# A change to a kernel

A Trainium2 kernel in raw Bass. Each change is traced through the code before it is run; then its result is given, and at the end why.

## The inputs

From the reference program:

~~~python
D_MODEL = 1024
BATCH = 1
SEQ = 512
DEPTH = 1
MEM_LEN = 256
HEAD_DIM = 64
N_DIFF_HEADS = 4
DIFF_V_DIM = 2 * HEAD_DIM
N_FOX_HEADS = 8
N_MEM_HEADS = 4
MEM_HEAD_DIM = D_MODEL // N_MEM_HEADS
D_FF = 4 * D_MODEL
N_BUCKETS = 32
MAX_DISTANCE = 128
Q_BLOCK = 128
EPS = 1e-6
DIFF_QK_W = N_DIFF_HEADS * 2 * HEAD_DIM
DIFF_V_W = N_DIFF_HEADS * DIFF_V_DIM
FOX_W = N_FOX_HEADS * HEAD_DIM
IN_SPLITS = [DIFF_QK_W, DIFF_QK_W, DIFF_V_W, FOX_W, FOX_W, FOX_W, N_FOX_HEADS, D_MODEL, D_MODEL]
IN_COLS = int(sum(IN_SPLITS))
IN_OFFSETS = [int(v) for v in np.cumsum(IN_SPLITS)[:-1]]
DEPTH_2 = 2
N_EVEN = (DEPTH_2 + 1) // 2
N_ODD = DEPTH_2 // 2
XA_HEADS = 4
XA_HEAD_DIM = D_MODEL // XA_HEADS
POOL_W = D_MODEL // 2
POOL_WINDOWS = (2, 4, 8, 16)
N_POOL_GROUPS = len(POOL_WINDOWS)
POOL_GROUP = POOL_W // N_POOL_GROUPS
CONV_W = D_MODEL // 2
CONV_K = 31
MLA_HEADS = 16
QK_NOPE = 64
QK_ROPE = 32
V_HEAD = 64
Q_LORA = 384
KV_LORA = 256
ROPE_THETA = 10000.0
D_FF_2 = 2816
def setup_inputs(seed=0):
    out = dict(first_inputs(seed))
    for name, value in second_inputs(seed + 1).items():
        if name != "x":
            out[name + "_2"] = value
    return out
def setup_inputs(seed=0):
    import zlib
    import numpy as np
    out = dict(_drawn_inputs(seed))
    spreads = {}
    factors = {'lambda_k1': 3.832,
     'lambda_q2': 4.063,
     'g_subln': 5.878,
     'g_mix': 3.012,
     'g_mem_q': 8.0,
     'g_mem_kv': 8.0,
     'g_mlp': 3.087,
     'norm_mix_g_2': 6.795,
     'norm_xa_g_2': 8.0,
     'norm_mem_g_2': 8.0,
     'norm_ffn_g_2': 5.169,
     'ffn_conv_b_2': 8.0,
     'pool_scale_2': 8.0,
     'conv_dw_b_2': 8.0,
     'conv_ln_g_2': 8.0,
     'conv_ln_b_2': 34.835,
     'mla_q_norm_g_2': 8.0,
     'mla_kv_norm_g_2': 8.0,
     'final_norm_g_2': 8.422}
    for name, (base, spread) in spreads.items():
        noise = np.random.default_rng([zlib.crc32(name.encode()), seed]).standard_normal(out[name].shape)
        drawn = base * np.exp(spread * noise) if base else spread * noise
        out[name] = __import__('jax').numpy.asarray(drawn.astype(out[name].dtype))
    for name, factor in factors.items():
        out[name] = (out[name] * factor).astype(out[name].dtype)
    return out
~~~

## The kernel

This version passes the check below. Parts that the changes do not touch are left out, as marked.

~~~python
from contextlib import ExitStack
import itertools
import numpy as np
import concourse.bass as bass
from concourse import mybir
ALU = mybir.AluOpType
ACT = mybir.ActivationFunctionType
F32 = mybir.dt.float32
FR = mybir.dt.float32r
BF16 = mybir.dt.bfloat16
I32 = mybir.dt.int32
AX_X = mybir.AxisListType.X
P = 128
T = 512
TT = T // P
D = 1024
KD = D // P
# ... lines 18 to 23 left out
DIFF_HEADS = 4
FOX_HEADS = 8
# ... lines 26 to 50 left out
        self.base = {}
    def add(self, name, who):
        self.base[name] = len(self.who)
# ... lines 54 to 64 left out
def attention_events(heads, lag, extra, after, fill, halves=()):
    ev = []
    n = heads * TT
    due = {}
    for step in range(n + lag + 8):
# ... lines 70 to 84 left out
        for kind in "VOMN":
            if not halves and (step, kind) in due and (kind in "VO" or "M" in extra):
                ev.append((kind, due[step, kind], 0))
        if lag <= step < n + lag:
            h, i = divmod(step - lag, TT)
            ev.append(("T", h, i))
            if i == TT - 1:
                for kind, wait in zip("VOPMN", after):
                    due[step + wait, kind] = h
        for kind, (part, apart) in itertools.product("VO", enumerate(halves)):
            if (step - apart, kind) in due:
                ev.append((kind, due[step - apart, kind], part))
    return ev
def pair_events(pairs, lag, extra, after, fill):
    ev = []
    n = pairs * TT
    due = {}
    for step in range(n + lag + 8):
        if step < n:
            p, i = divmod(step, TT)
            if "K" in extra and step == 0:
                ev.append(("K", 0, 0))
            ev.append(("S", p, i))
            if "K" in extra and p and i == 0:
# ... lines 109 to 121 stand in the diff
            if i == TT - 1:
                for kind, wait in zip("VOP", after):
                    due[step + wait, kind] = p
    return ev
def turned_groups(i):
    return 1 if i < 2 else 2
class Plan:
    def __init__(self):
        self.L = Ring()
        self.S = Ring()
# ... lines 132 to 136 left out
        self.events = {}
# ... lines 138 to 152 left out
def make_plan():
    p = Plan()
    L, S = p.L, p.S
# ... lines 156 to 178 left out
    def attention(name, heads, lag, score_who, per_score, t_who="a", v_who="v", v_groups=1, extra="",
                  after=(3, 3, 4, 3, 3), fills=(), halves=(), pairs=False):
        fill = {}
        for tag, _, _, _, places, per, _, steps, parts in fills:
            assert len(steps) == per * len(places) * parts
            for n, step in enumerate(steps):
                fill.setdefault(step, []).append((tag, *divmod(n, parts), parts))
        ev = pair_events(heads // 2, lag, extra, after, fill) if pairs else \
            attention_events(heads, lag, extra, after, fill, halves)
        at = {}
        for kind, h, i in ev:
            if kind == "S":
                at[kind, h, i] = len(S.who)
                S.who += [score_who] * per_score
            elif kind == "K":
                at[kind, h, i] = None
            elif kind == "M":
                at[kind, h, i] = len(S.who)
                S.who += ["a"]
            elif kind == "T":
                at[kind, h, i] = len(L.who)
                L.who += [t_who] * (turned_groups(i) if pairs else 1)
            elif kind == "V":
                at[kind, h, i] = len(L.who)
                L.who += [v_who] * v_groups
            elif kind == "G":
                tag, _, part, parts = h
                if part == parts - 1:
                    p.fill_pos.setdefault(tag, []).append(len(L.who))
                    L.who += [next(who for t, *_, who, _, _ in fills if t == tag)]
            elif kind in "OPN":
                at[kind, h, i] = at["V", h, i]
        p.events[name] = (ev, at)
        for tag, src, nk, width, places, per, _, _, parts in fills:
            p.block_base[tag] = len(p.blocks)
            for n, part in itertools.product(range(per * len(places)), range(parts)):
                at["G", (tag, n, part, parts), 0] = p.fill_pos[tag][n]
            for n, (r, c) in enumerate(places):
                p.blocks.append((src, nk, width, r, c))
                p.low_by.append("p")
                p.block_end.append(p.fill_pos[tag][per * n + per - 1] + 1)
    attention("diff", DIFF_HEADS, 2, "v", 2, extra="M", after=(1, 1, 0, 3, 4), fills=(
        ("qk_b", "w_in", 8, 256, [(0, c) for c in (1536, 1792, 2048, 2304)], 2, "v",
         [0, 0, 1, 2, 3, 3, 5, 6, 7, 7, 8, 8, 9, 10, 11, 11], 2),
        ("v_b", "w_in", 8, 256, [(0, c) for c in (2560, 2816)], 4, "a", [12, 13, 14, 15, 16, 17, 18, 19], 1)))
    attention("fox", FOX_HEADS, 2, "v", 2, extra="K", after=(1, 2, 2), pairs=True, fills=(
        ("gate_a", "w_in", 8, 256, [(0, 3080)], 2, "v", [0, 0, 1, 1], 2),
        ("proj_a", "w_diff_out", 4, 512, [(0, 0), (0, 512)], 4, "a", [2, 2, 3, 3, 3, 4, 4, 5], 1),
# ... lines 227 to 233 stand in the diff
        feat(f"xk{c}", wkv, "a", [0, 256, 512, 768], low_by="ppvv")
    def values(c, wkv, j):
        L.add(f"xv{c}{j}", "aa")
        p.halves(f"xv{c}{j}", wkv, D + 512 * j, 2, "p" if c == 1 else "v")
    def cross(c, wq, wkv, wo):
        if c != 1:
            keys(c, wkv)
            for j in (0, 1):
                values(c, wkv, j)
        norm({0: 1, 1: 5, 2: 8}[c])
        feat(f"xq{c}", wq, "v", [0, 256, 512, 768])
        attention(f"xa{c}", XA_HEADS, 3, "a", 1, after=(2, 2, 3, 3, 3), halves=(0, 2))
# ... lines 246 to 249 left out
        L.base[name] = len(L.who)
# ... lines 251 to 292 left out
    S.add("c_cols", "a")
    S.add("ckv", "a")
    for half in (0, 1):
        for j in (0, 1):
            L.add(f"uq{half}{j}", "a" * 3)
# ... lines 298 to 305 stand in the diff
    mlp("ffn1", FF2 // 256, [("ffn_w_up_2:1", FF2, "v"), ("ffn_w_up_2:1", 0, "v")], None, "ffn_w_down_2:1")
    S.add("out", "vvvv")
    return p
LAMBDA_INIT = 0.8 - 0.6 * 1.0
ROUND = 12582912.0
# ... lines 311 to 314 left out
def tap_order():
# ... lines 316 to 318 left out
    while any(left[q] < taps[q] for q in taps):
        some = [q for q in taps if left[q] < taps[q] and (q < 2 or len(order) >= 18) and last.get(q) != len(order) - 1]
        some = some or [q for q in taps if left[q] < taps[q] and (q < 2 or len(order) >= 18)]
        q = min(some, key=lambda q: (left[q], q))
        order.append((left[q], q, last.get(q)))
        last[q] = len(order) - 1
        left[q] += 1
    return order
# ... lines 327 to 334 stand in the diff
    return 8 * k - (8 if k > 3 else 0)
WHOLE = (1, 2, 5, 6, 8, 9)
def adds(k):
    return 7 if k in WHOLE else 6
def adds_base(k):
# ... lines 340 to 350 left out
    at, n = {}, 0
    for name, size in VECTORS:
        at[name] = n
        n += size // P
    return at, n
def build(nc, A, out):
    plan = make_plan()
    L, S = plan.L, plan.S
    COL, NCOL = vector_columns()
# ... lines 360 to 373 left out
    def weight(name):
        name, _, layer = name.partition(":")
        a = A[name]
        return a[int(layer or 0)] if len(a.shape) == 3 else a
    with ExitStack() as ctx:
# ... lines 379 to 383 left out
        A_hi, A_lo = sb("a_hi", [P, KD, T], FR), sb("a_lo", [P, KD, T], FR)
# ... lines 385 to 395 left out
        ident_bf, mask_bf = sb("ident_bf", [P, P], BF16), sb("mask_bf", [P, P], BF16)
# ... lines 397 to 401 left out
        mx, nm, ls, rl = small[:, 16:24], small[:, 24:32], small[:, 32:40], small[:, 40:48]
        warm = small[:, 48:59]
        eps96, kcol = small[:, 59:60], small[:, 60:64]
        qcol = cols[:, NCOL + 20:NCOL + 24]
        ck8 = sb("ck8", [P, TT * 8])[:, :]
        GKV = (COL["g_mem_kv"], COL["norm_mem_g_2"], COL["norm_mem_g_2"] + 8)
# ... lines 408 to 412 left out
        HALF = 13824
# ... lines 414 to 437 left out
        s_buf = ar(0, 4, T)
        def s_pair(i):
            o = P * i * (i + 1)
            return arena[:, o:o + 2 * P * (i + 1)].rearrange("p (e n) -> p e n", e=2)
# ... lines 442 to 453 left out
        def pt(h):
            return ar(2560 + 2048 * (h % 2), TT, T)
        R0 = 6656
        qa, ka, va = ar(R0, 4, T), ar(R0 + 2048, 4, T), ar(R0 + 4096, 4, T)
# ... lines 458 to 491 left out
        qh, vh, kh = ar(R0, 8, T), ar(10752, 4, T), ar(HALF, 8, T)
# ... lines 493 to 518 left out
        l_full, s_full = sem("l_full"), sem("s_full")
        l_free = {"v": sem("l_free_v"), "a": sem("l_free_a")}
        s_free = {"v": sem("s_free_v"), "a": sem("s_free_a")}
        n_sq, n_acc, n_rstd, n_hi, n_lo = (sem(s) for s in ("n_sq", "n_acc", "n_rstd", "n_hi", "n_lo"))
        setup_v, setup_a, v_step = sem("setup_v"), sem("setup_a"), sem("v_step")
        u_nm, u_exp, u_p = sem("neg_max_ready"), sem("exp_done"), sem("probs_ready")
        o_hi = sem("o_hi")
# ... lines 526 to 536 left out
        rope_k, rope_v, rope_q, kpe_put = sem("rope_k"), sem("rope_v"), sem("rope_q"), sem("kpe_put")
        n_vec_dmas = sum((COL[v] + n // P - 1) // P - COL[v] // P + 1 for v, n in VECTORS)
        def wait_group(e, ring, g, i=None, dg=0):
            e.wait_ge(l_full if ring is L else s_full, lin(lambda r: g + 1 + r * dg, i))
        def wait_read(e, ring, g, i=None, dg=0):
            free = l_free if ring is L else s_free
            who = ring.who[g if i is None else g + dg * (i if isinstance(i, int) else 1)]
            e.wait_ge(free[who], lin(lambda r: ring.done(g + r * dg)[1], i))
        def claim(e, ring, g, i=None, dg=0):
            if g >= 4:
                wait_read(e, ring, g - 4, i, dg)
# ... lines 548 to 553 left out
        def bank(ring, g):
            return (ps_l if ring is L else ps_s)[g % 4]
        def bank_pair(g):
            return ps_sums[:, g % 4:g % 4 + 2, :]
# ... lines 558 to 591 left out
        def pieces_for(b, c, j, k):
            order = piece_order(b)
            first, last = k * c + P * j, k * c + P * j + P - 1
# ... lines 595 to 605 left out
        def _(sp):
# ... lines 607 to 612 left out
            def load_block(b):
                src, nk, c, r0, c0 = plan.blocks[b]
                if b >= 2:
                    sp.wait_ge(w_hi_made, b - 1)
                    wait_low(sp, b - 2)
                w = weight(src)[r0:r0 + nk * P, c0:c0 + c].rearrange("(k p) c -> p k c", p=P)
                sp.dma_start(wview(w_raw, b % 2, nk, c), w).then_inc(w_loaded[b % 2], 16)
            def load_mem(c):
                m = A["mem"] if c == 0 else A["mem_2"]
                sp.dma_start(mem_st[c], m[0].rearrange("(t p) d -> p t d", p=P)).then_inc(ld_mem, 16)
# ... lines 623 to 625 left out
            for name, size in VECTORS:
# ... lines 627 to 629 left out
                while done < n:
                    m = min(n - done, P - (r + done) % P)
                    q = (r + done) % P
                    sp.dma_start(v_st[q:q + m, (r + done) // P, :], v[done:done + m, :]).then_inc(ld_vec, 16)
                    done += m
            sp.dma_start(once, once_d).then_inc(ld_once, 16)
            with nc.allow_non_contiguous_dma(reason="a few bytes of each"):
                sp.dma_start(rel, A["rel_bias"]).then_inc(ld_small, 16)
                for j, nme in enumerate(("lambda_q1", "lambda_k1", "lambda_q2", "lambda_k2")):
                    sp.dma_start(lams[:, j, :], A[nme].to_broadcast([P, 64])).then_inc(ld_small, 16)
                sp.dma_start(bf_col, A["b_forget"].rearrange("a h -> h a")).then_inc(ld_small, 16)
# ... lines 641 to 647 left out
            sp.wait_ge(setup_v, 3)
            wait_read(sp, S, S.base["table"])
            sp.dma_start(scratch, rrow).then_inc(ld_bias, 16)
            sp.wait_ge(ld_bias, 16)
            for h in range(DIFF_HEADS):
                sp.dma_start(bias_up[:, h, :], bass.AP(scratch.tensor, h * 640, [[1, P], [1, T]]))\
                    .then_inc(ld_bias, 16)
            load_range(4, BB["proj_b"] + 2)
            wait_group(sp, L, plan.events["fox"][1]["V", FOX_HEADS // 2 - 1, 0])
            load_mem(0)
            load_range(BB["proj_b"] + 2, BB["mlp"] + 3)
            wait_group(sp, L, L.base["mlp"])
            sp.dma_start(pool_wt, A["pool_w_2"][0].rearrange("g p d -> p g d")).then_inc(ld_pw, 16)
            load_mem(1)
            load_range(BB["mlp"] + 3, BB["xo1"] + 2)
# ... lines 663 to 669 stand in the diff
            sp.dma_start(g_row, A["final_norm_g_2"].rearrange("(a d) -> a d", a=1).to_broadcast([P, D])).then_inc(ld_gf, 16)
            load_range(BB["ffn1"] + 4, NB)
            o_d = out[0].rearrange("(t p) d -> p t d", p=P)
            for t in range(TT):
                for half in (0, 1):
                    o = slice(T * half, T * half + T)
                    wait_read(sp, *out_group(t, half))
                    sp.dma_start(o_d[:, t, o], o_st[:, t, o]).then_inc(st_out, 16)
            sp.wait_ge(st_out, 16 * 8)
        @block.gpsimd
        def _(pool):
# ... lines 681 to 700 left out
        def _(pe):
# ... lines 702 to 860 left out
            def flip():
                g = S.base["flip"]
                pe.wait_ge(ld_bias, 16 * 5)
                for h in range(DIFF_HEADS):
                    claim(pe, S, g + h)
                    pe.matmul(bank(S, g + h)[:, :], once[:, 0:P], bias_up[:, h, :], start=True, stop=True)\
                        .then_inc(s_full, 1)
# ... lines 868 to 882 left out
            ins.then_inc(s_full, 1)
# ... lines 884 to 891 left out
            ins.then_inc(s_full, 1)
            def attention(name, score, values, before=None, turned=None, subln=None, fills={}):
                ev, at = plan.events[name]
                for kind, h, i in ev:
                    g = at[kind, h, i]
                    if kind == "G":
                        fills[h[0]](g, *h[1:])
                    if kind == "S":
                        score(g, h, i)
                    if kind == "T":
                        turned(g, h, i)
                    if kind == "V":
                        values(g, h, i)
                    if kind == "M":
                        subln(g, h)
            def causal_turn(ubase, buf):
                def turned(g, h, i):
                    claim(pe, L, g)
                    u = TT * h + i
                    pe.wait_ge(u_p, ubase + u + 1)
                    for k in range(i + 1):
# ... lines 913 to 918 stand in the diff
                        j = e if turned_groups(i) == 2 else 0
                        if j == e:
                            claim(pe, L, g + j)
                        pe.wait_ge(u_p, ubase + 2 * (TT * p + i) + e + 1)
                        o = (e - j) * (i + 1)
                        for k in range(i + 1):
                            ins = turn(bank(L, g + j)[:, (o + k) * P:(o + k + 1) * P], s_pair(i)[:, e, k * P:(k + 1) * P])
                        if e or j + 1 < turned_groups(i):
                            ins.then_inc(l_full, 1)
                return turned
            def pair_values(name, vt):
                at = plan.events[name][1]
                def values(g, p, _):
                    claim(pe, L, g)
                    wait_read(pe, L, at["T", p, TT - 1] + 1)
                    for k in range(TT):
                        for e in (0, 1):
                            ins = pe.matmul(bank(L, g)[64 * e:64 * e + 64, k * P:T], vt(2 * p + e, k), pt_row(e, k),
# ... lines 937 to 949 stand in the diff
                    wait_read(pe, L, L.base["qk_a"] + 7)
                    wait_read(pe, S, S.base["flip"] + 3)
                n = P * (i + 1)
                for s in (0, 1):
                    claim(pe, S, g + s)
                    r = slice(64 * s, 64 * s + 64)
                    pe.matmul(bank(S, g + s)[:, 0:n], qa[r, h, i * P:(i + 1) * P], ka[r, h, 0:n],
                              start=True, stop=True).then_inc(s_full, 1)
            def diff_subln(g, h):
                claim(pe, S, g)
                pe.wait_ge(sub_sq, h + 1)
                pe.matmul(bank(S, g)[:, :], ones[:, :], nck[:, h % 2, :], start=True, stop=True)\
                    .then_inc(s_full, 1)
            def feat_fill(name, nk, c, xs, first=None):
                per, at = c // P, {}
                def group(g, n, part, parts):
                    if n == part == 0 and first:
                        first()
                    j = n // per
                    at[j] = feat(plan.block_base[name] + j, g - n % per, nk, c, xs, only=n % per, at=at.get(j),
                                 ks=range(nk * part // parts, nk * (part + 1) // parts))
                return group
            def tok_fill(name):
# ... lines 973 to 981 stand in the diff
                    claim(pe, S, g + e)
                    pe.matmul(bank(S, g + e)[:, 0:n], q, k[:, 0:n] if n < T else k, start=True, stop=False)
                for e in (0, 1):
                    pe.matmul(bank(S, g + e)[:, i * P:n], ident_bf[:, :], mask_bf[:, :], start=False, stop=True)\
                        .then_inc(s_full, 1)
            def fox_score(g, p, i):
# ... lines 988 to 990 left out
                masked_scores(g, i, [(qb[64 * e:64 * e + 64, p, i * P:(i + 1) * P], kb[64 * e:64 * e + 64, p, :])
                                     for e in (0, 1)])
            attention("fox", fox_score,
                      pair_values("fox", lambda h, k: vb[:, k, h * 64:(h + 1) * 64]),
                      turned=pair_turn("fox", U["fox"]),
                      fills={"proj_a": feat_fill("proj_a", 4, 512, xb, lambda: pe.wait_ge(sub_lo, DIFF_HEADS)),
# ... lines 997 to 999 left out
            stage("proj_b", xb, nk=4, c=512, nb=2,
                  ready=lambda k: wait_read(pe, L, plan.events["fox"][1]["V", k, 0]))
            def mem_turn(c, qs=range(4)):
                pe.wait_ge(mem_sc, 2 * (c + 1))
                for q in qs:
# ... lines 1005 to 1010 left out
                    ins.then_inc(l_full, 1)
# ... lines 1012 to 1021 left out
            def cross(c, k_norm):
# ... lines 1023 to 1028 left out
                def score(g, h, i):
                    claim(pe, S, g)
                    if i == 0:
                        wait_read(pe, L, L.base[f"xq{c}"] + 2 * h + 1)
                    for d in (0, 1):
                        ins = pe.matmul(bank(S, g)[:, 0:MEM], qT[:, 2 * h + d, i * P:(i + 1) * P],
                                        kT[:, 2 * h + d, :], start=d == 0, stop=d == 1)
                    ins.then_inc(s_full, 1)
                def turned(g, h, i):
# ... lines 1038 to 1043 left out
                def values(g, h, d):
                    wait_read(pe, L, at["T", h, TT - 1])
                    claim(pe, L, g)
                    for m in range(MT):
                        ins = pe.matmul(bank(L, g)[:, :], vM[:, m, h * 256 + d * P:h * 256 + (d + 1) * P],
                                        ptx(h)[:, m, :], start=m == 0, stop=m == MT - 1)
                    ins.then_inc(l_full, 1)
# ... lines 1051 to 1054 left out
            def mlp(name, nf, n_up, k_norm, lo_base):
# ... lines 1056 to 1087 left out
                pairs = (nf - 1) // 2
# ... lines 1089 to 1166 left out
            def latent_sums():
# ... lines 1168 to 1174 left out
                ins.then_inc(s_full, 1)
                claim(pe, S, g + 1)
                pe.matmul(bank(S, g + 1)[:, :], ones[:, :], cacc[:, 1, :], start=True, stop=True).then_inc(s_full, 1)
            def queries(half, j):
# ... lines 1179 to 1181 left out
                for q in range(3):
# ... lines 1183 to 1188 left out
                    ins.then_inc(l_full, 1)
            for half in (0, 1):
# ... lines 1191 to 1198 left out
                for q in range(4):
                    claim(pe, L, g + q)
                    for k in (0, 1):
                        xh, xl = latent_operand(3 + k)
                        o = slice(P * q, P * q + P)
                        ins = mm3(bank(L, g + q)[:, :], h[:, k, o], l[:, k, o], xh, xl, k == 0, k == 1)
                    ins.then_inc(l_full, 1)
                for t in range(TT):
                    claim(pe, L, g + 4 + t)
                    for k in (0, 1):
                        xh, xl = latent_operand(3 + k)
                        q = slice(t * P, (t + 1) * P)
                        ins = mm3(bank(L, g + 4 + t)[:, :], h[:, k, 512:1024], l[:, k, 512:1024], xh[:, q], xl[:, q],
# ... lines 1212 to 1230 stand in the diff
            mem_turn(2, (2, 3))
            stage("mla_o++", xa, nb=1)
            cross(2, 8)
            mlp("ffn1", FF2 // 256, 2, 9, UPB["ffn1"])
        @block.scalar
        def _(act):
            def hi(b, i=None, db=0):
# ... lines 1238 to 1243 left out
                act.activation(w_hi[:, b % 2, 0:size], w_raw[:, b % 2, 0:size], ACT.Copy).then_inc(w_hi_made, 1)
            def block_copies(name, nb, per, dst, cols=T):
                g, b = L.base[name], plan.block_base[name]
                for j in range(nb):
                    for q in range(per):
                        wait_group(act, L, g + per * j + q)
                        act.activation(dst(per * j + q), bank(L, g + per * j + q)[:, 0:cols], ACT.Copy)\
                            .then_inc(l_free["a"], 1)
# ... lines 1252 to 1255 left out
            def square(k, n, g_x, ring=L):
# ... lines 1257 to 1263 left out
                scale = cols[:, COL["g_final"] + n:COL["g_final"] + n + 1] if k == 4 else 1.0
                act.activation(sq[:, n % 2, :], x[:, n, :], ACT.Square, scale=scale).then_inc(done, 1)
            def z_hi(k, n, g_x):
                wait_read(act, L, g_x + n)
                act.activation(z_of(k)[0][:, n, :], x[:, n, :], ACT.Copy, scale=gain(k, n)).then_inc(n_hi, 1)
# ... lines 1269 to 1326 left out
            def values_out(g, v, n, c=256):
                wait_group(act, L, g)
                blk, t = divmod(n, TT)
                act.activation(v[:, t, c * blk:c * blk + c], bank(L, g)[:, 0:c], ACT.Copy,
                               scale=rcol[:, t:t + 1]).then_inc(l_free["a"], 1)
# ... lines 1332 to 1341 left out
            def copies_of_turned(name, copy_tiles):
                def t(g, h, i):
                    wait_group(act, L, g)
                    u = plan.events[name][1]
                    if h >= 2:
                        act.wait_ge(l_full, u["V", h - 2, 1 if name[0] == "x" else 0] + 1)
                    copy_tiles(g, h, i)
                return t
            def causal_copy(g, h, i):
                tiles = bank(L, g)[:, 0:(i + 1) * P].rearrange("p (k q) -> p k q", q=P)
                act.activation(pt(h)[:, 0:i + 1, i * P:(i + 1) * P], tiles, ACT.Copy).then_inc(l_free["a"], 1)
            def pair_copies(name):
                at = plan.events[name][1]
                def t(g, p, i):
                    if p:
                        wait_group(act, L, at["V", p - 1, 0])
                    n = (i + 1) * P
                    for j in range(turned_groups(i)):
                        wait_group(act, L, g + j)
                        if turned_groups(i) == 2:
                            dst, tiles = pt_tiles(i)[:, j], bank(L, g + j)[:, 0:n].rearrange("p (k q) -> p k q", q=P)
                        else:
                            dst = pt_tiles(i)
                            tiles = bank(L, g)[:, 0:2 * n].rearrange("p (e k q) -> p e k q", e=2, q=P)
                        act.activation(dst, tiles, ACT.Copy).then_inc(l_free["a"], 1)
                return t
# ... lines 1368 to 1383 left out
            ev, at = plan.events["diff"]
            copy_turned = copies_of_turned("diff", causal_copy)
            for kind, h, i in ev:
                g = at[kind, h, i]
                if kind == "S":
                    n = P * (i + 1)
                    for s in (0, 1):
# ... lines 1391 to 1393 left out
                        act.activation(b_, b_, ACT.Exp, bias=nm[:, u % 8:u % 8 + 1], scale=0.125,
                                       accum_out=ls[:, u % 8:u % 8 + 1]).then_inc(u_exp, 1)
# ... lines 1396 to 1436 left out
            ev, at = plan.events["fox"]
            copy_turned = pair_copies("fox")
            filled, gated = 0, 0
            for kind, h, i in ev:
# ... lines 1441 to 1443 left out
                if kind == "S":
                    n = TT * h + i
                    act.wait_ge(u_nm, NM["fox"] + n + 1)
                    for e in (0, 1):
                        u = 2 * n + e
                        act.activation(s_pair(i)[:, e, :], s_pair(i)[:, e, :], ACT.Exp, bias=nm[:, u % 8:u % 8 + 1],
                                       scale=0.125, accum_out=ls[:, u % 8:u % 8 + 1]).then_inc(u_exp, 1)
# ... lines 1451 to 1502 left out
            def cross(c, k_norm, after):
# ... lines 1504 to 1514 left out
                for kind, h, i in ev:
                    g = at[kind, h, i]
                    if kind == "S":
# ... lines 1518 to 1521 left out
                        act.activation(p_x[:, i, :], bank(S, g)[:, 0:MEM], ACT.Exp, bias=nm[:, u % 8:u % 8 + 1],
                                       scale=1 / 16, accum_out=ls[:, u % 8:u % 8 + 1]).then_inc(s_free["a"], 1)
# ... lines 1524 to 1558 left out
            def mlp(k_norm):
# ... lines 1560 to 1564 left out
                pairs = (nf - 1) // 2
# ... lines 1566 to 1638 left out
            for q in range(4):
                wait_group(act, L, L.base["pool_w"] + q)
                act.activation(A_hi[:, 4 + q, :], bank(L, L.base["pool_w"] + q)[:, :], ACT.Copy,
                               scale=cols[:, COL["pool_scale_2"] + q:COL["pool_scale_2"] + q + 1]).then_inc(ya_hi, 1)
# ... lines 1643 to 1656 left out
            for q in range(4):
                act.wait_ge(ln_y, q + 1)
                act.activation(ly[:, q, :], cvt[:, q, :], ACT.Silu,
                               bias=cols[:, COL["conv_ln_b_2"] + q:COL["conv_ln_b_2"] + q + 1]).then_inc(ln_s, 1)
# ... lines 1661 to 1682 left out
            def latent_rstd():
# ... lines 1684 to 1690 left out
                act.activation(crst, crst, ACT.Exp, scale=-0.5).then_inc(c_rs, 1)
                act.activation(qcol, qcol, ACT.Exp, scale=-0.5).then_inc(c_rs, 1)
                act.activation(kcol, kcol, ACT.Exp, scale=-0.5).then_inc(c_rs, 1)
# ... lines 1694 to 1705 left out
            for half in (0, 1):
                for j in (0, 1):
                    g = L.base[f"uq{half}{j}"]
                    for q in range(2):
# ... lines 1710 to 1712 left out
                        ins.then_inc(l_free["a"], 1)
                    wait_group(act, L, g + 2)
                    act.activation(rsh[:, 2 * j, :], bank(L, g + 2)[:, :], ACT.Copy).then_inc(l_free["a"], 1)
# ... lines 1716 to 1718 left out
                for j in (0, 1):
# ... lines 1720 to 1722 left out
                    ins.then_inc(rope_q, 1)
                if not half:
                    act.wait_ge(rope_k, 1)
                    act.wait_ge(c_lo, 5)
                    act.activation(kh[64:96, :, :], kpe[64:96, :].unsqueeze(1).broadcast_to((32, 8, T)), ACT.Copy)\
                        .then_inc(kpe_put, 1)
                    act.wait_ge(c_rs, 3)
                g = L.base[f"uk{half}"]
                for t in range(TT):
                    wait_group(act, L, g + 4 + t)
                    act.activation(vh[:, t, :], bank(L, g + 4 + t)[:, :], ACT.Copy, scale=kcol[:, t:t + 1])\
                        .then_inc(l_free["a"], 1)
# ... lines 1735 to 1757 stand in the diff
            ffn("ffn1", 9, 10)
            act.preload_act_table_set("natural_log_exp_and_others")
            for t in range(TT):
                for half in (0, 1):
                    n = 2 * t + half
                    ring, g = out_group(t, half)
                    wait_group(act, ring, g)
                    act.activation(o_sq[:, n, :], bank(ring, g)[:, :], ACT.Square, scale=1 / 32,
                                   accum_out=ls[:, n:n + 1]).then_inc(o_ss, 1)
                act.wait_ge(o_ss, 2 * t + 2)
                act.wait_ge(o_eps, t + 1)
                act.activation(rcol[:, t:t + 1], ls[:, n:n + 1], ACT.Ln, bias=rl[:, t:t + 1]).then_inc(o_ln, 1)
                act.wait_ge(o_ln, t + 1)
                act.activation(rcol[:, t:t + 1], rcol[:, t:t + 1], ACT.Exp, scale=-0.5).then_inc(o_rs, 1)
        @block.vector
        def _(dve):
            steps = [0]
            def step(ins):
                steps[0] += 1
                ins.then_inc(v_step, 1)
                return steps[0]
# ... lines 1779 to 1797 left out
            def z_low(k, n):
                hi_t, lo_t = z_of(k)
# ... lines 1800 to 1895 left out
            ev, at = plan.events["diff"]
# ... lines 1897 to 1962 left out
            def walk(name, heads, scores, exp_done, buf, width, values, filled=None):
                ev, at = plan.events[name]
                seen, normed = 0, 0
                for kind, h, i in ev:
                    g = at[kind, h, i]
                    upto = normed
                    if kind == "S":
                        scores(g, h, i)
                        upto = seen
                        seen += 1
                        if seen == heads * TT:
                            upto = seen
                    done = kind == "G" and ring_who(g) == "v" and h[2] == h[3] - 1
                    if done:
                        upto = seen
                    while normed < upto:
                        plain_norm(name, exp_done, buf, width, *divmod(normed, TT))
                        normed += 1
                    if done:
                        filled(g, *h[0:2])
                    if kind == "P":
                        values(g, h, i)
# ... lines 1985 to 1992 left out
            def walk_pairs(name, pairs, scores, exp_done, values, filled=None):
                ev, at = plan.events[name]
                seen, normed = 0, 0
                for kind, p, i in ev:
                    g = at[kind, p, i]
                    upto = normed
                    if kind == "S":
                        scores(g, p, i)
                        upto = seen
                        seen += 1
                        if seen == pairs * TT:
                            upto = seen
                    done = kind == "G" and ring_who(g) == "v" and p[2] == p[3] - 1
                    if done:
                        upto = seen
                    while normed < upto:
                        pair_norm(exp_done, *divmod(normed, TT))
                        normed += 1
                    if done:
                        filled(g, *p[0:2])
                    if kind == "P":
                        values(g, p)
            at_fox = plan.events["fox"][1]
            def fox_scores(g, p, i):
# ... lines 2017 to 2021 left out
                if p:
                    wait_group(dve, L, at_fox["T", p - 1, i] + turned_groups(i) - 1)
                rows = nck_first if p and i == 0 else nck
                for e in (0, 1):
                    wait_group(dve, S, g + e)
                    c = 8 * i + 2 * p + e
                    dve.scalar_tensor_tensor(out=s_pair(i)[:, e, :], in0=bank(S, g + e)[:, 0:n],
                                             scalar=ck8[:, c:c + 1], in1=rows[:, e, 0:n],
                                             op0=ALU.add, op1=ALU.add).then_inc(s_free["v"], 1)
                wait_read(dve, S, g + 1)
# ... lines 2032 to 2037 stand in the diff
                    dve.wait_ge(o_hi, OH[name] + p + 1)
                    dve.tensor_tensor(lo_t[:, first + p, :], bank(L, g)[:, :], hi_t[:, first + p, :].bitcast(F32),
                                      ALU.subtract).then_inc(l_free["v"], 1)
                return values
# ... lines 2042 to 2049 left out
            walk_pairs("fox", FOX_HEADS // 2, fox_scores, lambda p, i: dve.wait_ge(u_exp, 32 + 2 * (TT * p + i) + 2),
# ... lines 2051 to 2056 left out
            for n in range(KD):
# ... lines 2058 to 2060 left out
                dve.scalar_tensor_tensor(out=s_buf[:, n % 4, :], in0=gate(n), scalar=1.0, in1=bank(L, g)[:, :],
                                         op0=ALU.add, op1=ALU.mult).then_inc(l_free["v"], 1)
# ... lines 2063 to 2097 left out
            def residual(g, k, fill=iter(()), quick=False, between=None, behind=None):
                g0 = g
                def add(n):
                    g = g0 + n
                    if between:
                        name, turned = between
# ... lines 2104 to 2129 left out
            def cross(c, k_norm, after):
# ... lines 2131 to 2140 left out
                def scores(g, h, i):
                    u = TT * h + i
                    wait_group(dve, S, g)
                    step(dve.reduce_max(mx[:, u % 8:u % 8 + 1], bank(S, g)[:, 0:MEM], AX_X))
                    sync()
                    dve.tensor_scalar(nm[:, u % 8:u % 8 + 1], mx[:, u % 8:u % 8 + 1], -1 / 16, None, ALU.mult)\
                        .then_inc(u_nm, 1)
                def values(g, h, d):
                    wait_group(dve, L, g)
                    dve.wait_ge(o_hi, OH[name] + 2 * h + d + 1)
                    dve.tensor_tensor(A_lo[:, 2 * h + d, :], bank(L, g)[:, :],
                                      A_hi[:, 2 * h + d, :].bitcast(F32), ALU.subtract).then_inc(l_free["v"], 1)
# ... lines 2153 to 2156 left out
            def mlp():
# ... lines 2158 to 2175 left out
                pairs = (nf - 1) // 2
# ... lines 2177 to 2387 left out
            def latent_low(n):
                dve.wait_ge(c_hi, n + 1)
                hi_t, lo_t = latent_operand(n)
# ... lines 2391 to 2414 left out
            dve.tensor_tensor(kpe[kr, :], bank(L, g)[0:32, :], rst[0:32, :], ALU.mult).then_inc(l_free["v"], 1)
# ... lines 2416 to 2430 left out
            for half in (0, 1):
                for j in (0, 1):
                    wait_read(dve, L, L.base[f"uq{half}{j}"] + 2)
                    dve.wait_ge(rope_v, 2 * half + j)
                    v, turned = rsh[:, 2 * j, :], rsh[:, 2 * j + 1, :]
                    turn_half(v, turned, slice(0, P))
                    dve.tensor_tensor(v, v, turned, ALU.add).then_inc(rope_v, 1)
                g = L.base[f"uk{half}"]
                dve.wait_ge(c_rs, 1)
                for q in range(4):
                    wait_group(dve, L, g + q)
                    for e in (0, 1):
                        o = slice(64 * e, 64 * e + 64)
                        ins = dve.tensor_tensor(kh[0:64, 2 * q + e, :], bank(L, g + q)[o, :], crst[o, :], ALU.mult)
                    ins.then_inc(l_free["v"], 1)
# ... lines 2446 to 2460 stand in the diff
            dve.wait_ge(ld_gf, 16)
            for t in range(TT):
                dve.wait_ge(o_ss, 2 * t + 1)
                dve.tensor_scalar(rl[:, t:t + 1], ls[:, 2 * t:2 * t + 1], EPS, None, ALU.add).then_inc(o_eps, 1)
                dve.wait_ge(o_rs, t + 1)
                for half in (0, 1):
                    ring, g = out_group(t, half)
                    wait_group(dve, ring, g)
                    o = slice(T * half, T * half + T)
# ... lines 2470 to 2504 left out
~~~

## The check

Each version is built for the chip and then run in the instruction-level simulator with its race detector on. The run must end, and the outputs must be finite and agree with the reference within bounds. A version can fail by a data race, a semaphore race, a deadlock, NaN or inf, wrong values, a read of memory that it has not written, or a refusal by the build. The simulator fills memory that was never written with NaN and refuses most reads of bytes that still belong to an earlier tile.

## Change 1, to the kernel above

~~~diff
--- before.py
+++ after.py
@@ -109,13 +109,13 @@
                 ev.append(("K", p, 0))
             if "K" in extra and i == 1 and p + 1 < pairs:
                 ev.append(("K", p + 1, 1))
-        if (step, "P") in due:
-            ev.append(("P", due[step, "P"], 0))
+        for kind in "OP":
+            if (step, kind) in due:
+                ev.append((kind, due[step, kind], 0))
         for item in fill.get(step, ()):
             ev.append(("G", item, 0))
-        for kind in "VO":
-            if (step, kind) in due:
-                ev.append((kind, due[step, kind], 0))
+        if (step, "V") in due:
+            ev.append(("V", due[step, "V"], 0))
         if lag <= step < n + lag:
             p, i = divmod(step - lag, TT)
             ev.append(("T", p, i))
@@ -227,7 +227,7 @@
         ("gate_a+", "w_in", 8, 256, [(0, 3080 + c) for c in (256, 512, 768)], 2, "v",
          [5, 6, 6, 7, 7, 7, 8, 8, 9, 9, 10, 10], 2),
         ("gate_b", "w_in", 8, 256, [(0, 4104 + c) for c in (0, 256, 512, 768)], 2, "v",
-         [11, 11, 11, 12, 12, 13, 13, 14, 14, 15, 15, 15, 16, 16, 17, 17], 2)))
+         [11, 11, 12, 12, 13, 13, 14, 14, 15, 15, 15, 16, 16, 17, 18, 18], 2)))
     feat("proj_b", "w_fox_out", "v", [0, 512], nk=4, width=512)
     feat_around("w_o", "w_o", [0, 256, 512, 768], "memT0")
     def keys(c, wkv):
@@ -298,8 +298,7 @@
             p.weights(f"uq{half}{j}", "mla_w_uq_2", 3, 384, [(0, 768 * half + 384 * j)], 3)
         L.add(f"uk{half}", "v" * 4 + "a" * 4)
         p.weights(f"uk{half}", "mla_w_ukv_2", 2, 1024, [(0, 1024 * half)], 8)
-        attention(f"mla{half}", 8, 2, "a", 2, after=(1, 2, 2), pairs=True)
-        assert p.events[f"mla{half}"][1]["S", 0, 0] % 2 == 0
+        attention(f"mla{half}", 8, 3, "a", 1)
     feat_around("mla_o", "mla_w_o_2", [0, 256, 512, 768], "memT2")
     cross(2, "xa_wq_2:1", "xa_wkv_2:1", "xa_wo_2:1")
     norm(9)
@@ -327,8 +326,8 @@
 TAP_ORDER = tap_order()
 TAPS = len(TAP_ORDER)
 U = {"diff": 0, "fox": 16, "xa0": 48, "xa1": 64, "mla0": 80, "mla1": 112, "xa2": 144}
-NM = {"diff": 0, "fox": 32, "xa0": 48, "xa1": 64, "mla0": 80, "mla1": 96, "xa2": 112}
-OH = {"diff": 0, "fox": 4, "xa0": 8, "xa1": 16, "mla0": 24, "mla1": 28, "xa2": 32}
+NM = {"diff": 0, "fox": 32, "xa0": 48, "xa1": 64, "mla0": 80, "mla1": 112, "xa2": 144}
+OH = {"diff": 0, "fox": 4, "xa0": 8, "xa1": 16, "mla0": 24, "mla1": 32, "xa2": 40}
 UPB = {"mlp": 0, "ffn0": 32, "ffn1": 54}
 CB = {"ffn0": 0, "ffn1": 22}
 def n_base(k):
@@ -663,7 +662,7 @@
             wait_group(sp, L, plan.events["xa1"][1]["V", XA_HEADS - 1, 1])
             sp.dma_start(posi, A["positions_2"].to_broadcast([P, T])).then_inc(ld_pos, 16)
             load_range(BB["xo1"] + 2, BB["mla_o"] + 2)
-            wait_group(sp, L, plan.events["mla1"][1]["V", 3, 0])
+            wait_group(sp, L, plan.events["mla1"][1]["V", 7, 0])
             load_mem(2)
             load_range(BB["mla_o"] + 2, BB["ffn1"] + 4)
             wait_group(sp, L, L.base["ffn1"])
@@ -913,6 +912,16 @@
                         ins = turn(bank(L, g)[:, k * P:(k + 1) * P], buf(h, i)[:, k * P:(k + 1) * P])
                     ins.then_inc(l_full, 1)
                 return turned
+            def causal_values(name, rows, vt):
+                at = plan.events[name][1]
+                def values(g, h, _):
+                    claim(pe, L, g)
+                    wait_read(pe, L, at["T", h, TT - 1])
+                    for k in range(TT):
+                        ins = pe.matmul(bank(L, g)[rows(h), k * P:T], vt(h, k), pt(h)[:, k, k * P:T],
+                                        start=k == 0, stop=k == TT - 1)
+                    ins.then_inc(l_full, 1)
+                return values
             def pair_turn(name, ubase):
                 def turned(g, p, i):
                     for e in (0, 1):
@@ -937,13 +946,6 @@
                                             start=k == 0, stop=k == TT - 1)
                     ins.then_inc(l_full, 1)
                 return values
-            def diff_values(g, h, _):
-                claim(pe, L, g)
-                wait_read(pe, L, plan.events["diff"][1]["T", h, TT - 1])
-                for k in range(TT):
-                    ins = pe.matmul(bank(L, g)[:, k * P:T], va[:, k, h * P:(h + 1) * P], pt(h)[:, k, k * P:T],
-                                    start=k == 0, stop=k == TT - 1)
-                ins.then_inc(l_full, 1)
             def diff_score(g, h, i):
                 if h == 0 and i == 0:
                     wait_read(pe, L, L.base["v_a"] + 3)
@@ -973,9 +975,16 @@
                 def group(g, n, part, parts):
                     tok(plan.block_base[name] + n // TT, g - n % TT, 8, 256, xa, (n % TT,))
                 return group
-            attention("diff", diff_score, diff_values,
+            attention("diff", diff_score, causal_values("diff", lambda h: slice(0, P), lambda h, k: va[:, k, h * P:(h + 1) * P]),
                       turned=causal_turn(U["diff"], lambda h, i: s_diff(i, 0)), subln=diff_subln,
                       fills={"qk_b": feat_fill("qk_b", 8, 256, xa), "v_b": tok_fill("v_b")})
+            def masked_score(g, i, pairs):
+                n = P * (i + 1)
+                claim(pe, S, g)
+                for j, (q, k) in enumerate(pairs):
+                    pe.matmul(bank(S, g)[:, 0:n], q, k[:, 0:n] if n < T else k, start=j == 0, stop=False)
+                pe.matmul(bank(S, g)[:, i * P:n], ident_bf[:, :], mask_bf[:, :], start=False, stop=True)\
+                    .then_inc(s_full, 1)
             def masked_scores(g, i, both):
                 n = P * (i + 1)
                 for e, (q, k) in enumerate(both):
@@ -1212,19 +1221,20 @@
                                   k == 0, k == 1, swap=True)
                     ins.then_inc(l_full, 1)
                 at = plan.events[f"mla{half}"][1]
-                def score(g, p, i, half=half):
+                def score(g, h, i, half=half):
                     if i == 0:
-                        pe.wait_ge(rope_q, 2 * half + p // 2 + 1)
+                        pe.wait_ge(rope_q, 2 * half + h // 4 + 1)
                         pe.wait_ge(kpe_put, 1)
-                        wait_read(pe, L, L.base[f"uk{half}"] + p)
-                    if p == 0 and i == 0:
+                        wait_read(pe, L, L.base[f"uk{half}"] + h // 2)
+                    if h == 0 and i == 0:
                         wait_read(pe, L, L.base[f"uk{half}"] + 7)
-                    masked_scores(g, i, [(qh[0:96, 2 * p + e, i * P:(i + 1) * P], kh[0:96, 2 * p + e, :])
-                                         for e in (0, 1)])
-                attention(f"mla{half}", score, pair_values(f"mla{half}", lambda h, k: vh[:, k, h * 64:(h + 1) * 64]),
-                          turned=pair_turn(f"mla{half}", U[f"mla{half}"]))
+                    masked_score(g, i, [(qh[0:96, h, i * P:(i + 1) * P], kh[0:96, h, :])])
+                attention(f"mla{half}", score,
+                          causal_values(f"mla{half}", lambda h: slice(64 * (h % 2), 64 * (h % 2) + 64),
+                                        lambda h, k: vh[:, k, h * 64:(h + 1) * 64]),
+                          turned=causal_turn(U[f"mla{half}"], lambda h, i: s_buf[:, i, :]))
             def mo_ready(k):
-                wait_read(pe, L, plan.events[f"mla{k // 4}"][1]["V", k % 4, 0])
+                wait_read(pe, L, plan.events[f"mla{k // 4}"][1]["V", 2 * (k % 4) + 1, 0])
             stage("mla_o", xa, nb=2, ready=mo_ready)
             mem_turn(2, (0, 1))
             stage("mla_o+", xa, nb=1)
@@ -1735,23 +1745,23 @@
                 hi(plan.block_base[f"uk{half}"] + 2)
                 name = f"mla{half}"
                 ev, at = plan.events[name]
-                copy_turned = pair_copies(name)
-                for kind, p, i in ev:
-                    g = at[kind, p, i]
+                copy_turned = copies_of_turned(name, causal_copy)
+                for kind, h, i in ev:
+                    g = at[kind, h, i]
+                    n = P * (i + 1)
                     if kind == "S":
-                        act.wait_ge(u_nm, NM[name] + TT * p + i + 1)
-                        if p:
-                            wait_group(act, L, at["T", p - 1, i] + turned_groups(i) - 1)
-                        for e in (0, 1):
-                            u = 2 * (TT * p + i) + e
-                            act.activation(s_pair(i)[:, e, :], bank(S, g + e)[:, 0:P * (i + 1)], ACT.Exp,
-                                           bias=nm[:, u % 8:u % 8 + 1], scale=qcol[:, i:i + 1],
-                                           accum_out=ls[:, u % 8:u % 8 + 1]).then_inc(s_free["a"], 1)
+                        u = TT * h + i
+                        act.wait_ge(u_nm, NM[name] + u + 1)
+                        if u >= 4:
+                            wait_group(act, L, at["T", h - 1, i])
+                        act.activation(s_buf[:, i, 0:n], bank(S, g)[:, 0:n], ACT.Exp, bias=nm[:, u % 8:u % 8 + 1],
+                                       scale=qcol[:, i:i + 1], accum_out=ls[:, u % 8:u % 8 + 1]).then_inc(s_free["a"], 1)
                     if kind == "T":
-                        copy_turned(g, p, i)
+                        copy_turned(g, h, i)
                     if kind == "O":
+                        r = slice(64 * (h % 2), 64 * (h % 2) + 64)
                         wait_group(act, L, g)
-                        act.activation(A_hi[:, 4 * half + p, :], bank(L, g)[:, :], ACT.Copy).then_inc(o_hi, 1)
+                        act.activation(A_hi[r, 4 * half + h // 2, :], bank(L, g)[r, :], ACT.Copy).then_inc(o_hi, 1)
             mem_rstd(2)
             squares_and_z("mla_o", 4, 8, lambda ns: mem_parts(2, ns))
             cross(2, 8, 9)
@@ -2032,6 +2042,14 @@
                 step(dve.reduce_max(mx[:, a:a + 2], s_pair(i), AX_X))
                 sync()
                 dve.tensor_scalar(nm[:, a:a + 2], mx[:, a:a + 2], -0.125, None, ALU.mult).then_inc(u_nm, 1)
+            def half_values(name, hi_t, lo_t, first=0):
+                def values(g, h, _):
+                    r = slice(64 * (h % 2), 64 * (h % 2) + 64)
+                    wait_group(dve, L, g)
+                    dve.wait_ge(o_hi, OH[name] + h + 1)
+                    n = first + h // 2
+                    dve.tensor_tensor(lo_t[r, n, :], bank(L, g)[r, :], hi_t[r, n, :].bitcast(F32), ALU.subtract).then_inc(l_free["v"], 1)
+                return values
             def pair_values(name, hi_t, lo_t, first=0):
                 def values(g, p):
                     wait_group(dve, L, g)
@@ -2446,15 +2464,15 @@
                 dve.wait_ge(c_rs, 3)
                 name = f"mla{half}"
                 at = plan.events[name][1]
-                def scores(g, p, i):
-                    a = 2 * (TT * p + i) % 8
-                    wait_group(dve, S, g + 1)
-                    step(dve.reduce_max(mx[:, a:a + 2], bank_pair(g)[:, :, 0:P * (i + 1)], AX_X))
+                def scores(g, h, i):
+                    u, n = TT * h + i, P * (i + 1)
+                    wait_group(dve, S, g)
+                    step(dve.reduce_max(mx[:, u % 8:u % 8 + 1], bank(S, g)[:, 0:n], AX_X))
                     sync()
-                    dve.tensor_scalar(nm[:, a:a + 2], mx[:, a:a + 2], qcol[:, i:i + 1], -1.0, ALU.mult, ALU.mult)\
-                        .then_inc(u_nm, 1)
-                walk_pairs(name, 4, scores, lambda p, i, at=at: wait_read(dve, S, at["S", p, i] + 1),
-                           pair_values(name, A_hi, A_lo, 4 * half))
+                    dve.tensor_scalar(nm[:, u % 8:u % 8 + 1], mx[:, u % 8:u % 8 + 1], qcol[:, i:i + 1], -1.0,
+                                      ALU.mult, ALU.mult).then_inc(u_nm, 1)
+                walk(name, 8, scores, lambda h, i, at=at: wait_read(dve, S, at["S", h, i]), s_buf,
+                     lambda i: P * (i + 1), half_values(name, A_hi, A_lo, 4 * half))
             residual(L.base["mla_o"], 8, between=("mla_o", lambda ns: mem_keys(2, ns)))
             cross(2, 8, 9)
             ffn("ffn1", 1, 9, 10)
~~~

### Trace

1. Hunks in order.
- `pair_events`: O moves next to P, ahead of the fills; V stays after them.
- `gate_b`: fill steps altered, ending at 18.
- `mla{half}`: `attention(..., 8, 3, "a", 1)`, no pairs, default `after`; the parity assert goes.
- `NM`, `OH`: new offsets. Sync: `load_mem(2)` waits for V 7.
- PE: `causal_values` replaces `diff_values`; `masked_score` is new; mla score, values, turn and `mo_ready` go per head.
- Act: mla Exp into `s_buf`, copies into `pt(h)`, O into half rows of `A_hi`.
- DVE: `half_values`; mla scores through `walk`.

2. Fox event order. With lag 2, T(p,3) falls at step 4p+5, V at 4p+6, O and P at 4p+7. Does O run before its V has been issued? V(2) is at step 14 and O(2) at step 15, so the earlier place within step 15 still follows it. Act increments `o_hi` there, and DVE's P waits for it. O increments no ring semaphore, so the `l_free["a"]` count order is unaffected.

3. `gate_b` count: 2+2+2+2+3+2+1+2 = 16 = per 2 × places 4 × parts 2, so the assert holds. Groups n=5 (steps 15, 16) and n=6 (16, 17) are split. With group 4 at ring position X, T(3,1) is X+1, group 5 is X+2, T(3,2) is X+3 and X+4, and group 6 is X+5. Part 0 of group 5 claims X+2 and waits for the read of X-2. Part 0 of group 6 is issued after X+2 and waits for the read of X+1, which is T(3,1), issued in step 15. Neither claim waits on a group not yet issued.

4. Order of DVE's ring reads, since `l_free["v"]` is a count. Step 14: fill 3, then V(2). Step 15: P(2), then fill 4. Step 18: fill 7, then V(3). Step 19: P(3). Ring order and read order agree. The act code for `gated` is left out.

5. mla events. There are 32 units. S(u) is at step u, T(u) at u+3, V and O of head h at 4h+9. The last V and O are at 37 and P is due at 38; the range runs to step 42, so all come due. The lines emitting S and P in `attention_events` are left out. `at["V",h,0]` is one L group.

6. Constants. `u_nm` rises once per unit: mla0 80 to 112, mla1 112 to 144, xa2 144, which is the new `NM`. `o_hi` rises once per head: 24, 32, 40, which is `OH`. `U` allows 32 per half, and `causal_turn` waits for `ubase + u + 1` with u to 31, so it stays. `plain_norm`'s increment is left out.

7. Ring alignment after mla. S had 16×2 = 32 groups per half and now has 32×1. L had 4×(1+1+2+2)+4 = 28 and now has 32+8 = 40; both are multiples of 4, so the banks of later groups are unchanged. `masked_score` and DVE use only `bank(S, g)`, so the removed evenness assert guards no remaining mla access.

8. `s_buf` reuse. `ar(0, 4, T)` covers columns 0 to 2048, under `pt` at 2560. Trip u=0 has no wait. Trip u=4 writes row 0 after `wait_group(act, L, at["T", 0, 0])`; that T is at step 3. T(u) needs `u_p` for u; DVE norms unit u at step u+1, after `scores(u+1)`. At u=31, `seen == heads * TT` norms the remainder. In mla1, h=0 has no wait, but act's copy of T(7,3) in mla0 already waited for that group, and the Trainium skill states that matmuls complete in program order. No cycle appears: Exp(u) needs T(u-4), which needs norm(u-4), done on DVE three steps earlier.

9. `pt(h)` reuse: two slots, 2560 to 4608 and 4608 to 6656, ending exactly at `R0`. Copy T(2,0) at step 11 waits for V(0) of step 9 through `u["V", h - 2, 0] + 1`, since the name starts with "m". In mla1, heads 0 and 1 skip it; act's O(6) and O(7) had already waited for V(6) and V(7). Is every byte read by `pt(h)[:, k, k * P:T]` written? Copy i writes tiles k ≤ i at column block i, so row k has blocks k to 3, and `wait_read(pe, L, at["T", h, TT - 1])` orders the four copies. Earlier users of 2560 to 6656 are in left-out lines.

10. Small columns. `mx`, `nm`, `ls` use u % 8. Exp(u+8) waits for `u_nm` of u+8, which DVE emits after norms through u+6, and each norm follows `wait_read(dve, S, at["S", h, i])`. So `ls` is not overwritten before its reader and `nm` is not rewritten before Exp(u) ends. Between the max and the scaling stand `step` and `sync()`. `qcol` is covered by `dve.wait_ge(c_rs, 3)`.

11. PSUM. DVE reads the score bank, then act reads it after `u_nm`: ordered across the two engines. PE claims it after act's `s_free["a"]`. In `masked_score` the first product has `start=True` over 0:n, and the mask accumulates on the diagonal block inside it, so its bits are set.

12. Values write `bank(L, g)[64*(h%2) : +64]`; k=0 covers 0:T with start, and later k write suffixes. Act's O reads the same rows after `wait_group`; DVE reads after `o_hi`, `OH[name] + h + 1`. V's claim on the next lap waits for DVE's read. V(h) is at step 4h+9, and the fourth group after it is T at step 4h+13 or sooner; the P due at 4h+10 precedes it and needs no later PE work. Row starts 0 and 64 are on quadrant starts and equal on both sides.

13. Readiness. Heads 4 to 7 wait `rope_q` 2*half+2, matching pairs 2 and 3 before. Head 7 waits the read of `uk+3`, which writes `kh` 6 and 7. `vh` waits `uk + 7` once. For `mo_ready(k)`, tile k holds heads 2(k%4) and 2(k%4)+1; the wait on the second one's low part covers the first, by the DVE count. `load_mem(2)` waits for V 7, the last values product, so turns and values are finished.

14. New names. `causal_values` with rows 0:P is the old `diff_values` body. `half_values` returns a three-argument function, as `walk` calls it. The lambda binds `at`. `s_buf`, `walk` and `copies_of_turned` are printed; `plain_norm`'s body and what it does with `width` are not.

15. Weighing. No printed line gives a race, a cycle or a wrong index. The riskiest new access is act's Exp into a reused `s_buf` row, closed by `wait_group(act, L, at["T", h - 1, i])`. What remains open is unseen: the P line of `attention_events`, `plain_norm`, and the `pt` region's earlier tenants. The forecast is that it passes.

Verdict before the run: it passes the check (chance of passing: 85 in 100).

### Result

The version passed the check. It also gave the right result on a Trainium2 chip.

## Why change 1 passed

A near version failed with a data race:

~~~text
PsumBankConflict: PSUM bank conflict (core 0): PE WRITE(ps_l1) and the earlier Activation READ(ps_l1) both use PSUM bank 1, partitions 0-31, and nothing orders them: the earlier instruction is Activation instruction #165 and engine PE is only synchronized with Activation instructions through #163.
Prior Instruction I-12785 : ACT Activation wait:S[l_full]>=62 out=[dt.float32r@b_hi_set:[[2048, 128], [1, 512]]] in=[dt.float32@ps_l1_set:[[512, 128], [1, 512]], 0, 1, 0] func=ActivationFunctionType.Copy  update:S[o_hi]++1
[cut]
~~~

From that version to this one:

~~~diff
--- before.py
+++ after.py
@@ -110,11 +110,11 @@
             if "K" in extra and i == 1 and p + 1 < pairs:
                 ev.append(("K", p + 1, 1))
-        if (step, "P") in due:
-            ev.append(("P", due[step, "P"], 0))
+        for kind in "OP":
+            if (step, kind) in due:
+                ev.append((kind, due[step, kind], 0))
         for item in fill.get(step, ()):
             ev.append(("G", item, 0))
-        for kind in "VO":
-            if (step, kind) in due:
-                ev.append((kind, due[step, kind], 0))
+        if (step, "V") in due:
+            ev.append(("V", due[step, "V"], 0))
         if lag <= step < n + lag:
             p, i = divmod(step - lag, TT)
@@ -222,5 +222,5 @@
          [0, 0, 1, 2, 3, 3, 5, 6, 7, 7, 8, 8, 9, 10, 11, 11], 2),
         ("v_b", "w_in", 8, 256, [(0, c) for c in (2560, 2816)], 4, "a", [12, 13, 14, 15, 16, 17, 18, 19], 1)))
-    attention("fox", FOX_HEADS, 2, "v", 2, extra="K", after=(1, 2, 3), pairs=True, fills=(
+    attention("fox", FOX_HEADS, 2, "v", 2, extra="K", after=(1, 2, 2), pairs=True, fills=(
         ("gate_a", "w_in", 8, 256, [(0, 3080)], 2, "v", [0, 0, 1, 1], 2),
         ("proj_a", "w_diff_out", 4, 512, [(0, 0), (0, 512)], 4, "a", [2, 2, 3, 3, 3, 4, 4, 5], 1),
~~~

The delicate place is the fox stage's shared count `l_free["v"]`: DVE raises it for gate fills and for each pair's values group, and a claim tests only a total. It works only while DVE releases groups in ring order.

Here T(2,3) is at step 13, V(2) at 14, O and P at 15. `for kind in "OP"` stands ahead of the fills, so DVE releases V(2) through P, behind `dve.wait_ge(o_hi, OH[name] + p + 1)`, before fill 4. When PE claims the group four after V(2), the total includes act's finished read.

The near version had `after=(1, 2, 3)`: P(2) fell at step 16, so fill 4 of step 15 was released first, and its increment could meet the claim meant for V(2). The message fits: an act Copy that updates `o_hi` reads `ps_l1` while PE writes it, synchronized only through #163, not #165. Its printed wait is for `l_full` 62. Which pair this was is not named; every pair before the last has such a fill.

The kernel before the change was protected likewise: `after=(1, 2, 2)` with P ahead of the fills. The counting rule comes from the code; that two engines may not meet in one bank and quadrant comes from the message and the Trainium skill's PSUM page.

The trace in hindsight. Step 4 decided it: P(2) before fill 4, P(3) after fill 7, ring and read order equal. It worked only pairs 2 and 3; pairs 0 and 1 hold alike, with P(0) at step 7 and P(1) at step 11, ahead of those steps' fills. Step 3 placed group 5 at X+2, so its claim falls on X-2, which is V(2): the claim the near version could release early. One step is too broad: step 12's fourth group after V(h) is a T only for heads 0 to 5, since the last two T fall at steps 33 and 34; for heads 6 and 7 it belongs to a later stage, which does not change the verdict. Steps 4, 5, 6, 9 and 14 leaned on left-out lines: the `gated` code, the S and P lines of `attention_events`, `plain_norm` and earlier tenants of the `pt` columns. The pass settles those doubts for the simulator, and the chip's right result was reported separately. Step 15 named the `s_buf` row as riskiest; the near run points to the fox count.

To carry over. When an event's delay or place changes in a schedule whose ring slots are freed by one shared count per engine, check that the engine still releases groups in ring order, since a later group's increment can meet an earlier group's wait.
